# Conformer tail: last convolution chunk moved to the other accumulator banks, finer layer-norm hand-off, and parameter and weight-split work reordered

A Trainium2 kernel in raw Bass, reviewed for correctness before it was run.

## The reference

~~~python
import math
import jax, jax.numpy as jnp
from jax import lax
import numpy as np
D_MODEL = 2048
BATCH = 1
SEQ = 256
DEPTH = 2
N_MIXERS = 2
RMS_EPS = 1e-6
LN_EPS = 1e-5
CONV_WIDTH = 31
DA_HEADS = 8
DA_HEAD_DIM = D_MODEL // (2 * DA_HEADS)
DA_V_DIM = 2 * DA_HEAD_DIM
ROPE_THETA = 500000.0
ROT_DIM = DA_HEAD_DIM // 4
Q_BLOCK = 128
D_FF = 5504
FFN_CONV_WIDTH = 3
N_CONF = (DEPTH + 1) // 2
N_ATTN = DEPTH // 2
kernel_name = "hybrid_conformer_diffattn_convffn"
def rms_norm(x, g):
    xf = x.astype(jnp.float32)
    y = xf * lax.rsqrt(jnp.mean(xf * xf, axis=-1, keepdims=True) + RMS_EPS)
    return y.astype(x.dtype) * g
def layer_norm(x, g, b):
    xf = x.astype(jnp.float32)
    mu = jnp.mean(xf, axis=-1, keepdims=True)
    var = jnp.mean(jnp.square(xf - mu), axis=-1, keepdims=True)
    y = (xf - mu) * lax.rsqrt(var + LN_EPS)
    return y.astype(x.dtype) * g + b
def causal_dwconv(x, w, b):
    k = w.shape[0]
    c = x.shape[-1]
    y = lax.conv_general_dilated(
        x, w[:, None, :].astype(x.dtype), window_strides=(1,),
        padding=[(k - 1, 0)], dimension_numbers=("NWC", "WIO", "NWC"),
        feature_group_count=c)
    return y + b
def partial_rope(x, positions):
    half = ROT_DIM // 2
    inv_freq = ROPE_THETA ** (-jnp.arange(half, dtype=jnp.float32) / half)
    ang = positions.astype(jnp.float32)[..., None] * inv_freq
    cos = jnp.cos(ang)[:, :, None, :]
    sin = jnp.sin(ang)[:, :, None, :]
    xr = x[..., :ROT_DIM].astype(jnp.float32)
    x1, x2 = xr[..., :half], xr[..., half:]
    rot = jnp.concatenate([x1 * cos - x2 * sin, x2 * cos + x1 * sin], axis=-1)
    return jnp.concatenate([rot.astype(x.dtype), x[..., ROT_DIM:]], axis=-1)
def conformer_conv(x, w_in, b_in, dw, dw_b, ln_g, ln_b, w_out, b_out):
    h = x @ w_in + b_in
    a, gate = jnp.split(h, 2, axis=-1)
    h = a * jax.nn.sigmoid(gate)
    h = causal_dwconv(h, dw, dw_b)
    h = jax.nn.silu(layer_norm(h, ln_g, ln_b))
    return h @ w_out + b_out
def diff_attention(x, positions, w_qkv, lq1, lk1, lq2, lk2, subln_g, w_o, layer_idx):
    b, s, _ = x.shape
    qkv = x @ w_qkv
    q, k, v = jnp.split(qkv, [2 * DA_HEADS * DA_HEAD_DIM, 4 * DA_HEADS * DA_HEAD_DIM], axis=-1)
    q = q.reshape(b, s, 2 * DA_HEADS, DA_HEAD_DIM)
    k = k.reshape(b, s, 2 * DA_HEADS, DA_HEAD_DIM)
    v = v.reshape(b, s, DA_HEADS, DA_V_DIM)
    q = partial_rope(q, positions) * (DA_HEAD_DIM ** -0.5)
    k = partial_rope(k, positions)
    lam_init = 0.8 - 0.6 * math.exp(-0.3 * layer_idx)
    lam = (jnp.exp(jnp.sum(lq1.astype(jnp.float32) * lk1.astype(jnp.float32)))
           - jnp.exp(jnp.sum(lq2.astype(jnp.float32) * lk2.astype(jnp.float32)))
           + lam_init)
    n_blk = s // Q_BLOCK
    q_blocks = q.reshape(b, n_blk, Q_BLOCK, 2 * DA_HEADS, DA_HEAD_DIM).transpose(1, 0, 2, 3, 4)
    key_idx = jnp.arange(s)
    neg = jnp.finfo(jnp.float32).min
    def one_block(args):
        qi, blk = args
        sc = jnp.einsum("bqhd,bkhd->bhqk", qi, k).astype(jnp.float32)
        q_idx = blk * Q_BLOCK + jnp.arange(Q_BLOCK)
        mask = key_idx[None, :] <= q_idx[:, None]
        sc = jnp.where(mask, sc, neg)
        p = jax.nn.softmax(sc, axis=-1).reshape(b, DA_HEADS, 2, Q_BLOCK, s)
        a = p[:, :, 0] - lam * p[:, :, 1]
        return jnp.einsum("bhqk,bkhe->bqhe", a.astype(v.dtype), v)
    o = lax.map(one_block, (q_blocks, jnp.arange(n_blk)))
    o = o.transpose(1, 0, 2, 3, 4).reshape(b, s, DA_HEADS, DA_V_DIM)
    o = rms_norm(o, subln_g) * (1.0 - lam_init)
    return o.reshape(b, s, DA_HEADS * DA_V_DIM) @ w_o
def conv_ffn(x, w_gate, w_up, dw, dw_b, w_down):
    g = causal_dwconv(x @ w_gate, dw, dw_b)
    return (jax.nn.silu(g) * (x @ w_up)) @ w_down
def setup_inputs(seed: int = 0) -> dict:
    key = jax.random.key(seed)
    ks = jax.random.split(key, 32)
    f32 = jnp.float32
    D, F = D_MODEL, D_FF
    def nrm(k, shape, scale):
        return jax.random.normal(k, shape, f32) * scale
    x = jax.random.normal(ks[0], (BATCH, SEQ, D), f32)
    positions = jnp.broadcast_to(jnp.arange(SEQ, dtype=jnp.int32)[None, :], (BATCH, SEQ))
    return {
        "x": x,
        "positions": positions,
        "norm_mix": 1.0 + nrm(ks[1], (DEPTH, D), 0.01),
        "norm_ffn": 1.0 + nrm(ks[2], (DEPTH, D), 0.01),
        "norm_final": 1.0 + nrm(ks[3], (D,), 0.01),
        "conv_w_in": nrm(ks[4], (N_CONF, D, 2 * D), D ** -0.5),
        "conv_b_in": nrm(ks[5], (N_CONF, 2 * D), 0.01),
        "conv_dw": nrm(ks[6], (N_CONF, CONV_WIDTH, D), CONV_WIDTH ** -0.5),
        "conv_dw_b": nrm(ks[7], (N_CONF, D), 0.01),
        "conv_ln_g": 1.0 + nrm(ks[8], (N_CONF, D), 0.01),
        "conv_ln_b": nrm(ks[9], (N_CONF, D), 0.01),
        "conv_w_out": nrm(ks[10], (N_CONF, D, D), D ** -0.5),
        "conv_b_out": nrm(ks[11], (N_CONF, D), 0.01),
        "attn_w_qkv": nrm(ks[12], (N_ATTN, D, 2 * DA_HEADS * DA_HEAD_DIM * 2 + DA_HEADS * DA_V_DIM), D ** -0.5),
        "attn_lq1": nrm(ks[13], (N_ATTN, DA_HEAD_DIM), 0.1),
        "attn_lk1": nrm(ks[14], (N_ATTN, DA_HEAD_DIM), 0.1),
        "attn_lq2": nrm(ks[15], (N_ATTN, DA_HEAD_DIM), 0.1),
        "attn_lk2": nrm(ks[16], (N_ATTN, DA_HEAD_DIM), 0.1),
        "attn_subln_g": 1.0 + nrm(ks[17], (N_ATTN, DA_V_DIM), 0.01),
        "attn_w_o": nrm(ks[18], (N_ATTN, DA_HEADS * DA_V_DIM, D), (DA_HEADS * DA_V_DIM) ** -0.5),
        "ffn_w_gate": nrm(ks[19], (DEPTH, D, F), D ** -0.5),
        "ffn_w_up": nrm(ks[20], (DEPTH, D, F), D ** -0.5),
        "ffn_dw": nrm(ks[21], (DEPTH, FFN_CONV_WIDTH, F), FFN_CONV_WIDTH ** -0.5),
        "ffn_dw_b": nrm(ks[22], (DEPTH, F), 0.01),
        "ffn_w_down": nrm(ks[23], (DEPTH, F, D), F ** -0.5),
    }
def reference(x, positions, norm_mix, norm_ffn, norm_final,
              conv_w_in, conv_b_in, conv_dw, conv_dw_b, conv_ln_g, conv_ln_b,
              conv_w_out, conv_b_out,
              attn_w_qkv, attn_lq1, attn_lk1, attn_lq2, attn_lk2, attn_subln_g, attn_w_o,
              ffn_w_gate, ffn_w_up, ffn_dw, ffn_dw_b, ffn_w_down):
    for i in range(DEPTH):
        h = rms_norm(x, norm_mix[i])
        j = i // N_MIXERS
        if i % N_MIXERS == 0:
            mix = conformer_conv(h, conv_w_in[j], conv_b_in[j], conv_dw[j], conv_dw_b[j],
                                 conv_ln_g[j], conv_ln_b[j], conv_w_out[j], conv_b_out[j])
        else:
            mix = diff_attention(h, positions, attn_w_qkv[j], attn_lq1[j], attn_lk1[j],
                                 attn_lq2[j], attn_lk2[j], attn_subln_g[j], attn_w_o[j], i)
        x = x + mix
        h = rms_norm(x, norm_ffn[i])
        x = x + conv_ffn(h, ffn_w_gate[i], ffn_w_up[i], ffn_dw[i], ffn_dw_b[i], ffn_w_down[i])
    return rms_norm(x, norm_final)
_drawn_inputs = setup_inputs
def setup_inputs(seed=0):
    import zlib
    import numpy as np
    out = dict(_drawn_inputs(seed))
    spreads = {}
    factors = {'norm_mix': 5.653,
     'norm_ffn': 6.009,
     'norm_final': 34.613,
     'conv_b_in': 5.719,
     'conv_ln_g': 5.95,
     'conv_ln_b': 5.543,
     'conv_b_out': 9.286,
     'attn_lq1': 64.0,
     'attn_lk1': 51.52,
     'attn_subln_g': 64.0,
     'ffn_dw_b': 8.0,
     'conv_dw_b': 6.0,
     'attn_lq2': 5.556,
     'attn_lk2': 6.058}
    for name, (base, spread) in spreads.items():
        noise = np.random.default_rng([zlib.crc32(name.encode()), seed]).standard_normal(out[name].shape)
        drawn = base * np.exp(spread * noise) if base else spread * noise
        out[name] = __import__('jax').numpy.asarray(drawn.astype(out[name].dtype))
    for name, factor in factors.items():
        out[name] = (out[name] * factor).astype(out[name].dtype)
    return out
~~~

## The kernel before

This version passed the check below.

Parts that the change does not touch are left out, as marked.

~~~python
from contextlib import ExitStack
import numpy as np
import concourse.bass as bass
from concourse import mybir
P = 128
F32 = mybir.dt.float32
F32R = mybir.dt.float32r
I32 = mybir.dt.int32
ALU = mybir.AluOpType
ACT = mybir.ActivationFunctionType
AX = mybir.AxisListType
HEADS = 8
ROPE_THETA = 500000.0
RMS_EPS = 1e-6
LN_EPS = 1e-5
LAMBDA_INIT = 0.8 - 0.6 * float(np.exp(-0.3))
X_PARTS = 4
STAGES = 4
PIECES = 4
BANKS = 4
BLOCK_TILES = 16
PI_INT = int("3243F6A8885A308D313198A2E03707344A4093822299F31D0082EFA98EC4E6C89", 16)
def two_pi_pieces(scale_log2, count=5, bits=13):
    top = PI_INT.bit_length()
    rest, out = PI_INT, []
# ... lines 26 to 75 left out
def trunk(nc, x_in, positions, norm_mix, norm_ffn, norm_final, conv_w_in, conv_b_in, conv_dw, conv_dw_b,
          conv_ln_g, conv_ln_b, conv_w_out, conv_b_out, attn_w_qkv, attn_lq1, attn_lk1, attn_lq2, attn_lk2,
          attn_subln_g, attn_w_o, ffn_w_gate, ffn_w_up, ffn_dw, ffn_dw_b, ffn_w_down, rope_rows, dft_rows, out):
    _, T, D = x_in.shape
    F = ffn_w_gate.shape[2]
    STACK = conv_dw.shape[0]
    TAPS = STACK // 3 - 1
    FTAPS = ffn_dw.shape[1]
    KD, KF, TB = D // P, F // P, T // P
    FPAD = FTAPS - 1
    HALF = (3 * (P + TAPS - 1) // 2 - 1) // 2
    ROWS = HALF + 1
    SCALE = float(P) ** -0.5
    ROT = 32
    assert T == 256 and TB == 2 and KD == 16 and D == HEADS * 2 * P and F % P == 0 and KF % 2 == 1
    WIDE = 4 * P
    KB = BLOCK_TILES // 4
    CH = D // WIDE
    ND = (KF + KB - 1) // KB
    NB = {"conv_in": KD // KB, "conv_out": KD // KB, "down0": ND, "v": KD // KB, "wo": KD // KB, "down1": ND}
    B, C = {}, {}
# ... lines 97 to 102 left out
    BLOCKS = blocks
    ORDER = {name: [(c, j) for c in range(2 * CH if name == "conv_in" else CH) for j in range(NB[name])] for name in NB}
# ... lines 105 to 108 left out
    ENDS = {name: {ORDER[name].index((c, NB[name] - 1)): c for c in range(CH)} for name in NB}
    SHORT = {B[name] + ND * c + ND - 1 for name in ("down0", "down1") for c in range(CH)}
# ... lines 111 to 114 left out
    CONSTS = 6
    TAP_TURNS = {6: (0, 1), 7: (2, 3, 4), 8: (5, 6, 7)}
# ... lines 117 to 119 left out
    GATE = {"up0": 0, "up1": KF}
    BATCH = 1
# ... lines 122 to 126 left out
    STAT = {name: n for n, name in enumerate(["input", "conv_out", "down0", "wo", "down1"])}
    with ExitStack() as ctx:
        def sb(name, shape, dt=F32, stack=ctx):
            return stack.enter_context(nc.sbuf_tensor("sb_" + name, shape, dt))
        def sem(name):
            return ctx.enter_context(nc.semaphore(name))
# ... lines 133 to 225 left out
        acc = ctx.enter_context(nc.psum_tensor("acc", [P, BANKS, 2 * T], F32))
        aux = ctx.enter_context(nc.psum_tensor("aux", [P, 4, 2 * T], F32))
# ... lines 228 to 280 left out
        def _(sp):
# ... lines 282 to 391 left out
            for b, scaled_rows, cols in pieces:
                sp.wait_ge(scaled_rows, 1)
                sp.dma_start(out_v[b][:, cols], resid[:, b, cols]).then_inc(stored, 16)
            sp.wait_ge(stored, 16 * len(pieces))
        @block.gpsimd
        def _(pool):
# ... lines 398 to 410 left out
            MAGIC = 1.5 * 2.0 ** 23
            PIECE_COUNT, SCALES = 5, (18, 9, 0)
# ... lines 413 to 435 left out
        def _(act):
            act.dma_start(rows_d[:, :], norm_mix.rearrange("l (c p) -> (l c) p", p=P)).then_inc(par_d_loaded, 16)
            act.dma_start(stage[:, 0, WIDE:2 * WIDE], conv_w_in[0][P:2 * P, D:D + WIDE]).then_inc(tile_landed[1], 16)
            def warm_up(func, at=0):
                nc.scalar.activation(warm[:, at:at + 1], const[:, 0:1], func)
            def hi(i, n, h):
                per, first = n
                size, off = columns(first)[h], h * columns(first)[0]
# ... lines 444 to 449 left out
                nc.scalar.activation(w_hi[:, (2 * first + h) % PIECES, 0:size],
                                     stage[:, first % STAGES, off:off + size], ACT.Copy).then_inc(hi_ready, 1)
            def hi_tile(q):
                act.wait_ge(tile_landed[q], 16)
                nc.scalar.activation(w_hi[:, 0, WIDE * q:WIDE * (q + 1)], stage[:, 0, WIDE * q:WIDE * (q + 1)],
                                     ACT.Copy).then_inc(hi_ready if q else first_hi, 1)
            def copy_corr(i, base_block, block_n, chunk_n, corr_n):
                act.wait_ge(pieces_done, 2 * 4 * i + 2 * (base_block + block_n) + 2)
                nc.scalar.activation(corr[:, chunk_n % BANKS, :], acc[:, chunk_n % BANKS, T:2 * T],
                                     ACT.Copy).then_inc(corr_ready, 1)
            def operand(i, dst, src, scale, oper):
                nc.scalar.activation(dst, src, ACT.Copy, scale=scale).then_inc(operand_hi, 1)
            def squares(n, c, unit0):
                for b in range(TB):
# ... lines 464 to 471 left out
            def x_hi(q, part=range(4)):
                for k in [4 * q + f for f in part]:
                    act.wait_ge(x_turned, k + 1)
                    operand(0, normed[:, k, 0:T], aux[:, k % BANKS, 0:T], par_d[:, k:k + 1], 0)
            def x_squares(q):
                for b in range(TB):
# ... lines 478 to 485 left out
            def glu_hi(c):
                for b in range(TB):
                    act.wait_ge(glu_ready, TB * c + b + 1)
                    if c:
                        act.wait_ge(forward_done, 4 * (c - 1) + 2 * b + 2)
                    nc.scalar.activation(glu_op[:, b, 0, :], value_t[b], ACT.Copy).then_inc(glu_high, 1)
            def prod_hi(c, b):
                if c:
                    if b == 0:
                        act.wait_ge(source_done, c)
                    else:
                        act.wait_ge(inverse_done, TB * c)
                for m in range(2):
                    act.wait_ge(prod_ready, 4 * c + 2 * b + m + 1)
                    if b == 0 and m == 0:
                        act.wait_ge(dw_bias_loaded, 16 * TB * (c + 1))
                    nc.scalar.activation(prod_op[0:ROWS, b, m, 0, :], prod[0:ROWS, 2 * b + m, :], ACT.Copy).then_inc(prod_high, 1)
            def keep_conv(c, b, banks):
                act.wait_ge(inverse_done, TB * c + b + 1)
                if (c, b) == (CH - 1, TB - 1):
                    act.wait_ge(conv_measured, TB * CH)
                nc.scalar.activation(conv[:, b, WIDE * c:WIDE * (c + 1)], banks[:, b, :], ACT.Copy).then_inc(conv_kept, 1)
            def taps_hi():
                act.wait_ge(taps_loaded, 16)
                act.wait_ge(dft_loaded, 16)
                nc.scalar.activation(kern_op[:, :, :], dft_in[0:STACK, 6:8, :], ACT.Copy).then_inc(taps_high, 1)
                nc.scalar.activation(taps_op[:, :], rows_t[:, :], ACT.Copy).then_inc(taps_high, 1)
            def keep_taps(n):
                act.wait_ge(taps_turned, n + 1)
                nc.scalar.activation(tap_rows[0:HALF, n % 2, WIDE * (n // 2):WIDE * (n // 2 + 1)],
                                     aux[0:HALF, n % BANKS, :], ACT.Copy).then_inc(taps_kept, 1)
            act.wait_ge(par_kept, 1)
            act.wait_ge(const_ready, 3)
            warm_up(ACT.Square)
            for q in range(2):
                x_hi(0, [q])
                hi_tile(q)
            x_hi(0, [2, 3])
            hi(0, (0, 0), 1)
            x_hi(1)
            hi(0, (0, 1), 0)
            hi(0, (0, 1), 1)
            for at in range(len(ORDER["conv_in"]) - 1):
                c, j = divmod(at, 8)
                hi(0, (0, at + 2), 0)
                if at in (2, 3):
                    x_squares(2 * (at - 2))
                    x_squares(2 * (at - 2) + 1)
# ... lines 534 to 540 left out
                if 0 < c < CH - 1 and j == 6:
                    for b in range(TB):
                        keep_conv(c - 1, b, aux)
                if at == 7:
                    act.wait_ge(dft_loaded, 16)
                    nc.scalar.activation(dft_hi[:, :, :], dft_in[:, 0:6, :], ACT.Copy).then_inc(dft_high, 1)
                if c > 0 and j == 0:
                    glu_hi(c - 1)
                if c > 0 and j in (3, 4):
                    prod_hi(c - 1, j - 3)
                hi(0, (0, at + 2), 1)
                if at < 2:
                    x_hi(at + 2)
# ... lines 554 to 558 left out
                    nc.scalar.activation(cos_t[:, :], cos_t[:, :], ACT.Sin, bias=const[0:ROT, 2:3],
                                         scale=-1.0).then_inc(angle_acted, 1)
                    nc.scalar.activation(sin_t[:, :], sin_t[:, :], ACT.Sin, scale=rope_c[:, 1:2]).then_inc(angle_acted, 1)
            last = CH - 1
            glu_hi(last)
            keep_conv(last - 1, 0, acc)
            prod_hi(last, 0)
            keep_conv(last - 1, 1, acc)
            prod_hi(last, 1)
            keep_conv(last, 0, aux)
            hi(0, (0, B["conv_out"] + 1), 0)
            warm_up(ACT.Sqrt)
            for b in range(TB):
                act.wait_ge(ln_ready, b + 1)
                nc.scalar.activation(ln_root[:, b:b + 1], ln_mean[:, b, 1:2], ACT.Sqrt,
                                     bias=const[:, 1:2]).then_inc(ln_rooted, 1)
            keep_conv(last, 1, aux)
            warm_up(ACT.Silu, 1)
            def norm_quarter(q):
                for k in range(4 * q, 4 * q + 4):
                    act.wait_ge(ln_turned, k + 1)
                    if k >= BANKS:
                        act.wait_ge(operand_ready, OPER["norm"] + k - BANKS + 1)
                    nc.scalar.activation(corr[:, k % BANKS, :], aux[:, k % BANKS, 0:T], ACT.Silu,
                                         bias=par_c[:, KD + k:KD + k + 1], scale=par_c[:, k:k + 1]).then_inc(ln_silu, 1)
                    act.wait_ge(ln_silu, k + 1)
                    nc.scalar.activation(conv_op[:, k, 0:T], corr[:, k % BANKS, :], ACT.Copy).then_inc(operand_hi, 1)
            norm_quarter(0)
            hi(0, (0, B["conv_out"] + 1), 1)
            def norm_hi(n, c, gain):
                for f in range(4):
                    k = 4 * c + f
                    act.wait_ge(resid_turned, 4 * CH * (n - 1) + k + 1)
                    operand(0, normed[:, k, 0:T], aux[:, f, 0:T], par_d[:, gain * KD + k:gain * KD + k + 1], 0)
            def project(name, gain, ahead=2, norm=None):
                n, ends = STAT[name], ENDS[name]
                for at in range(CH * NB[name]):
                    m = B[name] + at
# ... lines 597 to 601 left out
                    if ahead <= at + 2 and m + 2 < BLOCKS:
                        hi(0, (0, m + 2), 0)
                    if before is not None and gain is not None:
                        norm_hi(n, before, gain)
                    if ahead <= at + 2 and m + 2 < BLOCKS:
                        hi(0, (0, m + 2), 1)
                    if at == CH * NB[name] - 2:
                        warm_up(ACT.Sqrt)
# ... lines 610 to 616 left out
            def up_turn(i, name, layer, first=None, pairs=2):
                for e in range(pairs):
                    n = B[name] + 2 * e
                    f = 2 * i + e
                    hi(i, (4, n + 2), 0)
                    copy_corr(i, B[name], 2 * e, C[name] + 2 * e, 0)
                    if e == 1:
                        hidden_high(i, name, 0)
                    elif first is None:
                        hidden_high(i - 1, name, 1)
                    hi(i, (4, n + 2), 1)
                    hi(i, (4, n + 3), 0)
                    act.wait_ge(gate_ready, GATE[name] + 2 * i + e + 1)
                    nc.scalar.activation(acted[:, e, :], scaled[:, e, :], ACT.Silu,
                                         bias=par_f[:, layer, bass.ds(FTAPS * KF + f, 1)]).then_inc(gate_acted, 1)
                    copy_corr(i, B[name], 2 * e + 1, C[name] + 2 * e + 1, 0)
                    hi(i, (4, n + 3), 1)
            def up(name, layer, before):
                up_turn(0, name, layer, before)
# ... lines 636 to 643 left out
            def exps(i):
                for e in range(2):
                    for b in range(TB):
                        if e == 0 and b == 0:
                            act.wait_ge(biased, i)
                        lo, up_ = (0, P) if b == 0 else (P, 3 * P)
                        nc.scalar.activation(expo[:, e, lo:up_], score[:, e, lo:up_], ACT.Exp,
                                             bias=biases[:, 2 * e + b:2 * e + b + 1], scale=SCALE,
                                             accum_out=sums[:, 2 * e + b:2 * e + b + 1]).then_inc(exped, 1)
            def keep_probs(i):
                act.wait_ge(prob_turned, i)
                nc.scalar.activation(probs_t[:, i - 1, :], aux[:, 2, 0:3 * P], ACT.Copy).then_inc(prob_kept, 1)
            def qk_turn(i, before):
                for j in range(4):
# ... lines 658 to 715 left out
            for b in range(TB):
# ... lines 717 to 723 left out
                if b == 0:
                    act.wait_ge(rms_ready, len(STAT))
                    act.wait_ge(gained, TB * (CH - 1))
                    rows = resid[:, 0, 0:D - WIDE]
                    nc.scalar.activation(rows, rows, ACT.Copy, scale=row_scale[:, n, 0:1]).then_inc(row_scaled[0], 1)
                else:
                    act.wait_ge(rms_ready, len(STAT) + 1)
                    rows = resid[:, 1, D - 2 * WIDE:D - WIDE]
                    nc.scalar.activation(rows, rows, ACT.Copy, scale=row_scale[:, n, 1:2]).then_inc(third_scaled, 1)
        @block.vector
        def _(dve):
            own = Steps(dve, dve_step)
            def lo(i, n, h):
                per, first = n
                size, off = columns(first)[h], h * columns(first)[0]
# ... lines 739 to 742 left out
            def chunk_sum(dst, i, chunk_n, corr_n):
# ... lines 744 to 746 left out
                dve.wait_ge(evacuated, 4 * i + chunk_n + 1 + BANKS)
            def low_part(dst, src, scale, count):
                dve.wait_ge(operand_hi, count)
                nc.vector.scalar_tensor_tensor(out=dst[:, T:2 * T], in0=src, scalar=scale,
                                               in1=dst[:, 0:T].bitcast(F32), op0=ALU.mult,
# ... lines 752 to 771 left out
            nc.vector.memset(const[:, 2:3], float(np.pi / 2)).then_inc(const_ready, 1)
            def keep(n, dst, src):
                dve.wait_ge(par_turned, n + 1)
                nc.vector.tensor_copy(dst, src).then_inc(par_kept, 1)
            dve.wait_ge(consts_ready, CONSTS)
            keep(0, par_d[:, 0:2 * KD], acc[:, 0, 0:2 * KD])
            dve.wait_ge(par_kept, 1)
            def lo_tile(q):
                if q:
                    dve.wait_ge(hi_ready, 1)
                else:
                    dve.wait_ge(first_hi, 1)
                cols = slice(WIDE * q, WIDE * (q + 1))
                nc.vector.tensor_tensor(w_lo[:, 0, cols], stage[:, 0, cols], w_hi[:, 0, cols].bitcast(F32),
                                        ALU.subtract).then_inc(lo_ready if q else first_lo, 1)
            def x_lo(q, part=range(4)):
                for k in [4 * q + f for f in part]:
                    low_part(normed[:, k, :], aux[:, k % BANKS, 0:T], par_d[:, k:k + 1], OPER["x"] + k + 1)
            def keep_gate(c):
                dve.wait_ge(in_rows_loaded, 16 * 2 * (c + 1))
                dve.wait_ge(pieces_done, 2 * (8 * c + 4))
                for b in range(TB):
                    nc.vector.scalar_tensor_tensor(out=gate_t[b], in0=acc[:, b, :], scalar=row_scale[:, 0, b:b + 1],
                                                   in1=in_rows[:, c % 2, 0, :], op0=ALU.mult,
                                                   op1=ALU.add).then_inc(evacuated, 1)
            def glu(c):
                for b in range(TB):
                    if c == CH - 1 and b == 0:
                        dve.wait_ge(rows_done, 1)
                    else:
                        dve.wait_ge(pieces_done, 2 * (8 * c + 8))
                    nc.vector.scalar_tensor_tensor(out=value_t[b], in0=acc[:, TB + b, :], scalar=row_scale[:, 0, b:b + 1],
                                                   in1=in_rows[:, c % 2, 1, :], op0=ALU.mult,
                                                   op1=ALU.add).then_inc(evacuated, 1)
# ... lines 806 to 821 left out
                    nc.vector.tensor_tensor(prod[0:HALF, 2 * b + m, :], aux[0:HALF, 2 * b + m, :],
                                            tap_rows[0:HALF, m, WIDE * c:WIDE * (c + 1)],
                                            ALU.mult).then_inc(prod_ready, 1)
            def prod_lo(c, b):
                for m in range(2):
                    dve.wait_ge(prod_high, 4 * c + 2 * b + m + 1)
                    nc.vector.tensor_tensor(prod_op[0:ROWS, b, m, 1, :], prod[0:ROWS, 2 * b + m, :],
                                            prod_op[0:ROWS, b, m, 0, :].bitcast(F32),
                                            ALU.subtract).then_inc(prod_split, 1)
            def measure_conv(c, b):
                if (c, b) == (CH - 1, TB - 1):
                    dve.wait_ge(inverse_done, TB * CH)
                    src = aux[:, b, :]
                else:
                    dve.wait_ge(conv_kept, TB * c + b + 1)
                    src = conv[:, b, WIDE * c:WIDE * (c + 1)]
                nc.vector.bn_stats(ln_sum[:, b, c, :], src).then_inc(conv_measured, 1)
            def taps_lo():
                dve.wait_ge(taps_high, 2)
                nc.vector.tensor_tensor(kern_op[64:STACK, :, :], dft_in[64:STACK, 6:8, :],
                                        kern_op[64:STACK, :, :].bitcast(F32), ALU.subtract).then_inc(taps_ready, 1)
                nc.vector.tensor_tensor(taps_op[32:64, :], rows_t[32:64, :], taps_op[32:64, :].bitcast(F32),
                                        ALU.subtract).then_inc(taps_ready, 1)
            def norm_split(k):
                dve.wait_ge(operand_hi, OPER["norm"] + k + 1)
                nc.vector.tensor_tensor(conv_op[:, k, T:2 * T], corr[:, k % BANKS, :],
                                        conv_op[:, k, 0:T].bitcast(F32), ALU.subtract).then_inc(operand_ready, 1)
            own.turn(0, 1 + 3)
            for q in range(2):
                x_lo(0, [q])
                lo_tile(q)
            x_lo(0, [2, 3])
            lo(0, (0, 0), 1)
            x_lo(1)
            lo(0, (0, 1), 0)
            lo(0, (0, 1), 1)
            for at in range(len(ORDER["conv_in"]) - 1):
                c, j = divmod(at, 8)
                lo(0, (0, at + 2), 0)
                if at == X_PARTS:
                    row_squares(STAT["input"])
                    taps_lo()
                    row_scales(STAT["input"], True)
                if j == 4:
                    keep_gate(c)
                if c > 0 and j == 0:
                    glu(c - 1)
                if c > 0 and j in (3, 4):
                    multiply(c - 1, j - 3)
                    prod_lo(c - 1, j - 3)
                if 0 < c < CH - 1 and j == 6:
                    for b in range(TB):
                        measure_conv(c - 1, b)
                if at != 9:
                    lo(0, (0, at + 2), 1)
                if at < 2:
                    x_lo(at + 2)
                if at == 5:
                    nc.vector.memset(prod[:, :, :], 0.0).then_inc(prod_cleared, 1)
                if at == 7:
                    dve.wait_ge(dft_high, 1)
                    nc.vector.tensor_tensor(dft_lo[:, :, :], dft_in[:, 0:6, :], dft_hi[:, :, :].bitcast(F32),
                                            ALU.subtract).then_inc(dft_ready, 1)
                if at == 9:
                    keep(1, par_c[:, :], aux[:, 1, 0:2 * KD + 2])
                    nc.vector.tensor_copy(par_d[:, 2 * KD:4 * KD], aux[:, 1, 2 * T - 2 * KD:2 * T])
                    dve.wait_ge(par_turned, 3)
                    for k in range(FTAPS + 1):
                        ins = nc.vector.tensor_copy(par_f[:, :, k * KF:(k + 1) * KF],
                                                    aux[:, 0, k * 2 * KF:(k + 1) * 2 * KF
                                                        ].rearrange("p (l f) -> p l f", l=2))
                    ins.then_inc(par_kept, 1)
                    dve.wait_ge(par_kept, 3)
                    own.mark(nc.vector.tensor_scalar(subln[:, :], par_c[:, 2 * KD:2 * KD + 2], 1.0 - LAMBDA_INIT, None,
                                                     ALU.mult))
                    lo(0, (0, at + 2), 1)
                if at == 6:
                    dve.wait_ge(lam_loaded, 64)
                    own.mark(nc.vector.tensor_tensor(lam_prod[:, :, :], lam_rows[:, 0:2, :], lam_rows[:, 2:4, :], ALU.mult))
                    own.wait()
                    nc.vector.tensor_reduce(lam_sum[:, 0:2], lam_prod[:, :, :], AX.X, ALU.add).then_inc(lam_summed, 1)
                if at == 7:
                    dve.wait_ge(lam_exped, 1)
                    own.mark(nc.vector.tensor_tensor(lam_neg[:, :], lam_exp[:, 1:2], lam_exp[:, 0:1], ALU.subtract))
                    own.wait()
                    own.mark(nc.vector.tensor_scalar(lam_neg[:, :], lam_neg[:, :], LAMBDA_INIT, None, ALU.subtract))
                if at == 14:
                    dve.wait_ge(angle_ready, 1)
# ... lines 910 to 917 left out
            for b in range(TB):
                measure_conv(last, b)
                dve.wait_ge(conv_measured, TB * last + b + 1)
                nc.vector.bn_aggr(ln_mean[:, b, :], ln_sum[:, b, :, :]).then_inc(ln_ready, 1)
            own.done()
            own.turn(0, TB)
            for b in range(TB):
                dve.wait_ge(ln_rooted, b + 1)
                own.mark(nc.vector.reciprocal(ln_root[:, b:b + 1], ln_root[:, b:b + 1]))
            for q in range(CH):
                for b in range(TB):
                    if q == 0:
                        own.wait(b + 1)
                    elif q == CH - 1:
                        dve.wait_ge(conv_kept, TB * last + b + 1)
                    cols = conv[:, b, WIDE * q:WIDE * (q + 1)]
                    nc.vector.tensor_scalar(cols, cols, ln_mean[:, b, 0:1], ln_root[:, b:b + 1], ALU.subtract,
                                            ALU.mult).then_inc(ln_scaled, 1)
                if q == 1:
                    for k in range(2):
                        norm_split(k)
                    lo(0, (0, B["conv_out"] + 1), 0)
                if q == 2:
                    for k in range(2, 4):
                        norm_split(k)
                    lo(0, (0, B["conv_out"] + 1), 1)
            own.done()
            def norm_quarter(q):
# ... lines 946 to 954 left out
            def evict(name, c, at):
                dve.wait_ge(pieces_done, 2 * (B[name] + at + 1))
                for b in range(TB):
                    cols = resid[:, b, WIDE * c:WIDE * (c + 1)]
                    unit = C[name] + TB * c + b
                    nc.vector.tensor_tensor(cols, acc[:, unit % BANKS, :], cols, ALU.add).then_inc(evacuated, 1)
            def norm_low(name, c, gain):
                for f in range(4):
                    k = 4 * c + f
                    low_part(normed[:, k, :], aux[:, f, 0:T], par_d[:, gain * KD + k:gain * KD + k + 1],
                             OPER[name] + k + 1)
            def regain(c):
                dve.wait_ge(gain_loaded, 16)
                dve.wait_ge(squared, TB * (CH * STAT["down1"] + c + 1))
                for b in range(TB):
                    cols = resid[:, b, WIDE * c:WIDE * (c + 1)]
                    nc.vector.tensor_tensor(cols, cols, gain_rows[:, WIDE * c:WIDE * (c + 1)],
                                            ALU.mult).then_inc(gained, 1)
            def project(name, gain, bias=False, ahead=2, norm=None):
# ... lines 974 to 976 left out
                for at in range(CH * NB[name]):
# ... lines 978 to 981 left out
                    if ahead <= at + 2 and m + 2 < BLOCKS:
                        lo(0, (0, m + 2), 0)
                    if before is not None and gain is not None:
                        norm_low(name, before, gain)
                    if at in ends and (gain is not None or ends[at] < CH - 1):
                        evict(name, ends[at], at)
                    if ahead <= at + 2 and m + 2 < BLOCKS:
                        lo(0, (0, m + 2), 1)
                    if gain is None and at - 2 in ends:
                        regain(ends[at - 2])
# ... lines 992 to 1119 left out
            MAXIMA, COMBINE = 2 + 4, 2 + 2
# ... lines 1121 to 1193 left out
            def last_rows(b):
# ... lines 1195 to 1199 left out
                unit = C["down1"] + TB * (CH - 1) + b
                nc.vector.tensor_tensor(cols, acc[:, unit % BANKS, :], cols, ALU.add).then_inc(evacuated, 1)
            def last_scale(b):
                dve.wait_ge(squared, TB * (CH * n + CH - 1) + b + 1)
# ... lines 1204 to 1223 left out
        def _(pe):
            def block_mm(i, blocks_per_turn, block_n, chunk_n, operand, arrivals=(), halfway=None):
# ... lines 1226 to 1228 left out
                for h in range(2):
# ... lines 1230 to 1233 left out
                    for q in range(0, KD // 2, 2):
                        for p in (q, q + 1):
                            for tile, count in arrivals:
                                if tile == k + p:
                                    pe.wait_ge(operand_ready, count)
                            high_product(bank, slot, p, operand, k + p, k + p == 0)
                        for p in (q, q + 1):
# ... lines 1241 to 1249 left out
            def wide_block(name, at, operand, tiles, arrivals=(), halfway=None, between=None):
# ... lines 1251 to 1255 left out
                for h in range(2):
# ... lines 1257 to 1261 left out
                    for q in range(columns(n)[h] // WIDE):
# ... lines 1263 to 1267 left out
                        for tile, count in arrivals:
                            if tile == k:
                                pe.wait_ge(operand_ready, count)
                        wide = slice(WIDE * q, WIDE * (q + 1))
                        for b in range(TB):
# ... lines 1273 to 1321 left out
            def stat(n):
# ... lines 1323 to 1326 left out
                ins.then_inc(stat_ready, 1)
            def turn_rows(bank, at, src, rows):
                return nc.tensor.transpose(aux[:, bank, at:at + rows], src, ident[0:rows, 0:rows])
            def keep_clock(out, count):
                for _ in range(count):
                    nc.tensor.matmul(out, ones[:, :], ident[:, :], start=True, stop=True)
            pe.wait_ge(consts_ready, 3)
            keep_clock(acc[:, 3, 0:P], 5)
            def turn_x(q, part=range(4)):
                pe.wait_ge(x_first if q == 0 and 0 in part else x_loaded[q], 16)
# ... lines 1337 to 1352 left out
            def turn_params():
                pe.wait_ge(taps_kept, 2 * CH)
                pe.wait_ge(par_c_loaded, 16 * 4)
                turn_rows(1, 2 * T - 2 * KD, rows_n[:, :], 2 * KD)
                turn_rows(1, 0, rows_c[:, :], 2 * KD + 2).then_inc(par_turned, 1)
                pe.wait_ge(par_f_loaded, 16 * 4)
                for k in range(FTAPS + 1):
                    ins = turn_rows(0, k * 2 * KF, rows_f[:, k, :], 2 * KF)
                ins.then_inc(par_turned, 1)
            def triple(out, stationary, moving, begin, end):
                (s_hi, s_lo), (m_hi, m_lo) = stationary, moving
                nc.tensor.matmul(out, s_hi, m_hi, start=begin, stop=False)
                nc.tensor.matmul(out, s_hi, m_lo, start=False, stop=False)
                return nc.tensor.matmul(out, s_lo, m_hi, start=False, stop=end)
            def forward(c, rows=range(TB)):
                if c == 0:
                    pe.wait_ge(dft_ready, 1)
                    pe.wait_ge(par_kept, 3)
                elif c < CH - 1:
                    pe.wait_ge(conv_kept, TB * c)
                for b in rows:
                    pe.wait_ge(glu_split, TB * c + b + 1)
                    for m in range(2):
                        triple(aux[0:HALF, 2 * b + m, :], (dft_hi[:, m, 0:HALF], dft_lo[:, m, 0:HALF]),
                               (glu_op[:, b, 0, :], glu_op[:, b, 1, :]), True, True).then_inc(forward_done, 1)
            def inverse(c, banks):
                for b in range(TB):
                    for source in range(b + 1):
                        for m in range(2):
                            at = 2 + 2 * (b - source) + m
                            pe.wait_ge(prod_split, 4 * c + 2 * source + m + 1)
                            ins = triple(banks[:, b, :], (dft_hi[0:ROWS, at, :], dft_lo[0:ROWS, at, :]),
                                         (prod_op[0:ROWS, source, m, 0, :], prod_op[0:ROWS, source, m, 1, :]),
                                         source == 0 and m == 0, source == b and m == 1)
                        if b and source == 0:
                            ins.then_inc(source_done, 1)
                    ins.then_inc(inverse_done, 1)
            pe.wait_ge(par_d_loaded, 16)
            nc.tensor.transpose(acc[:, 0, 0:2 * KD], rows_d[:, :], ident[0:2 * KD, 0:2 * KD]).then_inc(par_turned, 1)
            turn_x(0, [0, 1])
            keep_clock(acc[:, 3, 0:P], 6)
            pe.wait_ge(par_kept, 1)
            def start_x(at, k):
                if at == 0 and k == 1:
# ... lines 1397 to 1399 left out
            for at in range(len(ORDER["conv_in"])):
# ... lines 1401 to 1408 left out
                elif 0 < c < CH - 1 and j == 5:
                    halfway = lambda: inverse(c - 1, aux)
                if at == len(ORDER["conv_in"]) - 1:
                    rows_first("conv_in", at, [at], normed, KD)
                    break
                wide_block("conv_in", at, normed, KD, [(k, OPER["x"] + k + 1) for k in range(KD)] if at < 4 else (),
                           halfway, start_x)
            pe.wait_ge(evacuated, BANKS + C["conv_out"] - TB)
            forward(CH - 1, [0])
            inverse(CH - 2, acc)
            forward(CH - 1, [1])
            inverse(CH - 1, aux)
            keep_clock(aux[:, 3, 0:P], 9)
            def turn_norm(q):
                pe.wait_ge(ln_scaled, TB * (q + 1))
                for k in range(4 * q, 4 * q + 4):
                    if q:
                        pe.wait_ge(ln_silu, k + 1 - BANKS)
                    for b in range(TB):
                        ins = nc.tensor.transpose(aux[:, k % BANKS, b * P:(b + 1) * P], conv[:, b, k * P:(k + 1) * P],
                                                  ident[:, :])
                    ins.then_inc(ln_turned, 1)
            def next_norm(at, k):
                if at % 2 == 1 and at < 2 * CH - 1 and k == 1:
                    turn_norm(at // 2 + 1)
            pe.wait_ge(conv_kept, TB * CH)
            turn_norm(0)
            project("conv_out", conv_op, KD, [(k, OPER["norm"] + k + 1) for k in range(KD)], next_norm)
            def up(name, before):
                arrivals = [(0, OPER[name] - 4)] + [(KD - 4 + f, OPER[name] - 3 + f) for f in range(4)]
                block_mm(0, 4, B[name], C[name], normed, arrivals, lambda: turn_resid(before, CH - 1))
                block_mm(0, 4, B[name] + 1, C[name] + 1, normed, halfway=lambda: stat(STAT[before]))
                for j in range(2, 4):
                    block_mm(0, 4, B[name] + j, C[name] + j, normed)
                with pe.Fori(1, KF // 2) as i:
# ... lines 1444 to 1478 left out
            def v_block(i, j):
# ... lines 1480 to 1482 left out
                for h in range(2):
                    pe.wait_ge(lo_ready, 2 * first + h + 1)
                    slot = (2 * first + h) % PIECES
                    for q in range(2):
                        k = 4 * j + 2 * h + q
                        wide = slice(4 * P * q, 4 * P * (q + 1))
                        for b in range(TB):
                            bank = (C["v"] + 2 * i + b) % BANKS
                            high, low = normed[:, k, b * P:(b + 1) * P], normed[:, k, T + b * P:T + (b + 1) * P]
                            nc.tensor.matmul(acc[:, bank, :], high, w_hi[:, slot, wide], start=k == 0, stop=False)
                            nc.tensor.matmul(acc[:, bank, :], high, w_lo[:, slot, wide], start=False, stop=False)
                            ins = nc.tensor.matmul(acc[:, bank, :], low, w_hi[:, slot, wide], start=False,
                                                   stop=k == KD - 1)
                    ins.then_inc(pieces_done, 1)
# ... lines 1497 to 1542 left out
_OUT = (1, 256, 2048)
_NAMES = ["x", "positions", "norm_mix", "norm_ffn", "norm_final", "conv_w_in", "conv_b_in", "conv_dw", "conv_dw_b",
          "conv_ln_g", "conv_ln_b", "conv_w_out", "conv_b_out", "attn_w_qkv", "attn_lq1", "attn_lk1", "attn_lq2",
          "attn_lk2", "attn_subln_g", "attn_w_o", "ffn_w_gate", "ffn_w_up", "ffn_dw", "ffn_dw_b", "ffn_w_down"]
def kernel(**inputs):
# ... lines 1548 to 1553 left out
    arrays["in_rope_rows"] = np.stack([np.tile(frequency, 2), np.repeat([-1.0, 1.0], half)], 1).astype(np.float32)
# ... lines 1555 to 1559 left out
    args = [nc.dram_tensor(k, a.shape, mybir.dt.from_np(a.dtype), kind="ExternalInput").ap()
            for k, a in arrays.items()]
    out = nc.dram_tensor("out_dram", _OUT, F32, kind="ExternalOutput").ap()
# ... lines 1563 to 1566 left out
~~~

## The change

The change shortens the path from the depthwise convolution into the output projection. The last inverse transform goes to `acc` banks 2 and 3, so `aux` is free for the normalised transposes. The first quarter is scaled in two pieces and turned as each arrives, and the last `keep_conv` copy moves behind the first SiLU quarter. The parameter copies run one block earlier on the vector engine, and the second half of the first weight block is split before x tiles 2 and 3.

~~~diff
--- before.py
+++ after.py
@@ -499,13 +499,13 @@
                     act.wait_ge(prod_ready, 4 * c + 2 * b + m + 1)
                     if b == 0 and m == 0:
                         act.wait_ge(dw_bias_loaded, 16 * TB * (c + 1))
                     nc.scalar.activation(prod_op[0:ROWS, b, m, 0, :], prod[0:ROWS, 2 * b + m, :], ACT.Copy).then_inc(prod_high, 1)
-            def keep_conv(c, b, banks):
+            def keep_conv(c, b, banks, at_bank=0):
                 act.wait_ge(inverse_done, TB * c + b + 1)
                 if (c, b) == (CH - 1, TB - 1):
                     act.wait_ge(conv_measured, TB * CH)
-                nc.scalar.activation(conv[:, b, WIDE * c:WIDE * (c + 1)], banks[:, b, :], ACT.Copy).then_inc(conv_kept, 1)
+                nc.scalar.activation(conv[:, b, WIDE * c:WIDE * (c + 1)], banks[:, at_bank + b, :], ACT.Copy).then_inc(conv_kept, 1)
             def taps_hi():
                 act.wait_ge(taps_loaded, 16)
                 act.wait_ge(dft_loaded, 16)
                 nc.scalar.activation(kern_op[:, :, :], dft_in[0:STACK, 6:8, :], ACT.Copy).then_inc(taps_high, 1)
@@ -519,10 +519,10 @@
             warm_up(ACT.Square)
             for q in range(2):
                 x_hi(0, [q])
                 hi_tile(q)
+            hi(0, (0, 0), 1)
             x_hi(0, [2, 3])
-            hi(0, (0, 0), 1)
             x_hi(1)
             hi(0, (0, 1), 0)
             hi(0, (0, 1), 1)
             for at in range(len(ORDER["conv_in"]) - 1):
@@ -564,16 +564,15 @@
             keep_conv(last - 1, 0, acc)
             prod_hi(last, 0)
             keep_conv(last - 1, 1, acc)
             prod_hi(last, 1)
-            keep_conv(last, 0, aux)
+            keep_conv(last, 0, acc, TB)
             hi(0, (0, B["conv_out"] + 1), 0)
             warm_up(ACT.Sqrt)
             for b in range(TB):
                 act.wait_ge(ln_ready, b + 1)
                 nc.scalar.activation(ln_root[:, b:b + 1], ln_mean[:, b, 1:2], ACT.Sqrt,
                                      bias=const[:, 1:2]).then_inc(ln_rooted, 1)
-            keep_conv(last, 1, aux)
             warm_up(ACT.Silu, 1)
             def norm_quarter(q):
                 for k in range(4 * q, 4 * q + 4):
                     act.wait_ge(ln_turned, k + 1)
@@ -583,8 +582,9 @@
                                          bias=par_c[:, KD + k:KD + k + 1], scale=par_c[:, k:k + 1]).then_inc(ln_silu, 1)
                     act.wait_ge(ln_silu, k + 1)
                     nc.scalar.activation(conv_op[:, k, 0:T], corr[:, k % BANKS, :], ACT.Copy).then_inc(operand_hi, 1)
             norm_quarter(0)
+            keep_conv(last, 1, acc, TB)
             hi(0, (0, B["conv_out"] + 1), 1)
             def norm_hi(n, c, gain):
                 for f in range(4):
                     k = 4 * c + f
@@ -827,12 +827,24 @@
                     dve.wait_ge(prod_high, 4 * c + 2 * b + m + 1)
                     nc.vector.tensor_tensor(prod_op[0:ROWS, b, m, 1, :], prod[0:ROWS, 2 * b + m, :],
                                             prod_op[0:ROWS, b, m, 0, :].bitcast(F32),
                                             ALU.subtract).then_inc(prod_split, 1)
+            def keep_params():
+                keep(1, par_c[:, :], aux[:, 1, 0:2 * KD + 2])
+                nc.vector.tensor_copy(par_d[:, 2 * KD:4 * KD], aux[:, 1, 2 * T - 2 * KD:2 * T])
+                dve.wait_ge(par_turned, 3)
+                for k in range(FTAPS + 1):
+                    ins = nc.vector.tensor_copy(par_f[:, :, k * KF:(k + 1) * KF],
+                                                aux[:, 0, k * 2 * KF:(k + 1) * 2 * KF
+                                                    ].rearrange("p (l f) -> p l f", l=2))
+                ins.then_inc(par_kept, 1)
+                dve.wait_ge(par_kept, 3)
+                own.mark(nc.vector.tensor_scalar(subln[:, :], par_c[:, 2 * KD:2 * KD + 2], 1.0 - LAMBDA_INIT, None,
+                                                 ALU.mult))
             def measure_conv(c, b):
                 if (c, b) == (CH - 1, TB - 1):
                     dve.wait_ge(inverse_done, TB * CH)
-                    src = aux[:, b, :]
+                    src = acc[:, TB + b, :]
                 else:
                     dve.wait_ge(conv_kept, TB * c + b + 1)
                     src = conv[:, b, WIDE * c:WIDE * (c + 1)]
                 nc.vector.bn_stats(ln_sum[:, b, c, :], src).then_inc(conv_measured, 1)
@@ -849,10 +861,10 @@
             own.turn(0, 1 + 3)
             for q in range(2):
                 x_lo(0, [q])
                 lo_tile(q)
+            lo(0, (0, 0), 1)
             x_lo(0, [2, 3])
-            lo(0, (0, 0), 1)
             x_lo(1)
             lo(0, (0, 1), 0)
             lo(0, (0, 1), 1)
             for at in range(len(ORDER["conv_in"]) - 1):
@@ -871,31 +883,19 @@
                     prod_lo(c - 1, j - 3)
                 if 0 < c < CH - 1 and j == 6:
                     for b in range(TB):
                         measure_conv(c - 1, b)
-                if at != 9:
-                    lo(0, (0, at + 2), 1)
+                if at == 8:
+                    keep_params()
+                lo(0, (0, at + 2), 1)
                 if at < 2:
                     x_lo(at + 2)
                 if at == 5:
                     nc.vector.memset(prod[:, :, :], 0.0).then_inc(prod_cleared, 1)
                 if at == 7:
                     dve.wait_ge(dft_high, 1)
                     nc.vector.tensor_tensor(dft_lo[:, :, :], dft_in[:, 0:6, :], dft_hi[:, :, :].bitcast(F32),
                                             ALU.subtract).then_inc(dft_ready, 1)
-                if at == 9:
-                    keep(1, par_c[:, :], aux[:, 1, 0:2 * KD + 2])
-                    nc.vector.tensor_copy(par_d[:, 2 * KD:4 * KD], aux[:, 1, 2 * T - 2 * KD:2 * T])
-                    dve.wait_ge(par_turned, 3)
-                    for k in range(FTAPS + 1):
-                        ins = nc.vector.tensor_copy(par_f[:, :, k * KF:(k + 1) * KF],
-                                                    aux[:, 0, k * 2 * KF:(k + 1) * 2 * KF
-                                                        ].rearrange("p (l f) -> p l f", l=2))
-                    ins.then_inc(par_kept, 1)
-                    dve.wait_ge(par_kept, 3)
-                    own.mark(nc.vector.tensor_scalar(subln[:, :], par_c[:, 2 * KD:2 * KD + 2], 1.0 - LAMBDA_INIT, None,
-                                                     ALU.mult))
-                    lo(0, (0, at + 2), 1)
                 if at == 6:
                     dve.wait_ge(lam_loaded, 64)
                     own.mark(nc.vector.tensor_tensor(lam_prod[:, :, :], lam_rows[:, 0:2, :], lam_rows[:, 2:4, :], ALU.mult))
                     own.wait()
@@ -923,15 +923,15 @@
             own.turn(0, TB)
             for b in range(TB):
                 dve.wait_ge(ln_rooted, b + 1)
                 own.mark(nc.vector.reciprocal(ln_root[:, b:b + 1], ln_root[:, b:b + 1]))
-            for q in range(CH):
+            for q, first, count in ((0, 0, 2), (0, 2, 2), *((q, 4 * q, 4) for q in range(1, CH))):
                 for b in range(TB):
-                    if q == 0:
+                    if first == 0:
                         own.wait(b + 1)
                     elif q == CH - 1:
                         dve.wait_ge(conv_kept, TB * last + b + 1)
-                    cols = conv[:, b, WIDE * q:WIDE * (q + 1)]
+                    cols = conv[:, b, P * first:P * (first + count)]
                     nc.vector.tensor_scalar(cols, cols, ln_mean[:, b, 0:1], ln_root[:, b:b + 1], ALU.subtract,
                                             ALU.mult).then_inc(ln_scaled, 1)
                 if q == 1:
                     for k in range(2):
@@ -1374,15 +1374,15 @@
                     pe.wait_ge(glu_split, TB * c + b + 1)
                     for m in range(2):
                         triple(aux[0:HALF, 2 * b + m, :], (dft_hi[:, m, 0:HALF], dft_lo[:, m, 0:HALF]),
                                (glu_op[:, b, 0, :], glu_op[:, b, 1, :]), True, True).then_inc(forward_done, 1)
-            def inverse(c, banks):
+            def inverse(c, banks, at_bank=0):
                 for b in range(TB):
                     for source in range(b + 1):
                         for m in range(2):
                             at = 2 + 2 * (b - source) + m
                             pe.wait_ge(prod_split, 4 * c + 2 * source + m + 1)
-                            ins = triple(banks[:, b, :], (dft_hi[0:ROWS, at, :], dft_lo[0:ROWS, at, :]),
+                            ins = triple(banks[:, at_bank + b, :], (dft_hi[0:ROWS, at, :], dft_lo[0:ROWS, at, :]),
                                          (prod_op[0:ROWS, source, m, 0, :], prod_op[0:ROWS, source, m, 1, :]),
                                          source == 0 and m == 0, source == b and m == 1)
                         if b and source == 0:
                             ins.then_inc(source_done, 1)
@@ -1416,13 +1416,18 @@
             pe.wait_ge(evacuated, BANKS + C["conv_out"] - TB)
             forward(CH - 1, [0])
             inverse(CH - 2, acc)
             forward(CH - 1, [1])
-            inverse(CH - 1, aux)
+            inverse(CH - 1, acc, TB)
             keep_clock(aux[:, 3, 0:P], 9)
             def turn_norm(q):
-                pe.wait_ge(ln_scaled, TB * (q + 1))
+                if q:
+                    pe.wait_ge(ln_scaled, 2 * TB + TB * q)
+                if q == 1:
+                    pe.wait_ge(conv_kept, TB * CH)
                 for k in range(4 * q, 4 * q + 4):
+                    if k in (0, 2):
+                        pe.wait_ge(ln_scaled, TB * (k // 2 + 1))
                     if q:
                         pe.wait_ge(ln_silu, k + 1 - BANKS)
                     for b in range(TB):
                         ins = nc.tensor.transpose(aux[:, k % BANKS, b * P:(b + 1) * P], conv[:, b, k * P:(k + 1) * P],
@@ -1430,9 +1435,9 @@
                     ins.then_inc(ln_turned, 1)
             def next_norm(at, k):
                 if at % 2 == 1 and at < 2 * CH - 1 and k == 1:
                     turn_norm(at // 2 + 1)
-            pe.wait_ge(conv_kept, TB * CH)
+            pe.wait_ge(conv_kept, TB * CH - 1)
             turn_norm(0)
             project("conv_out", conv_op, KD, [(k, OPER["norm"] + k + 1) for k in range(KD)], next_norm)
             def up(name, before):
                 arrivals = [(0, OPER[name] - 4)] + [(KD - 4 + f, OPER[name] - 3 + f) for f in range(4)]
~~~

## The check

The check is the build for the chip, then a run in the instruction-level simulator with its race detector on. The run must end, and the outputs must be finite and agree with the reference within bounds. The ways it can end:

A. it passes
B. a data race: two accesses to the same memory (SBUF, PSUM or DRAM) that nothing orders, a PSUM bank conflict among them
C. a semaphore race: a wait that different increments can meet, or an increment or clear that is not ordered with a wait and can change what the wait sees
D. deadlock or hang: instructions wait on each other for ever, whether the build finds the cycle, the simulator stops, or the run times out
E. NaN or inf turns up in an output or on the way
F. wrong values: finite, but they differ from the reference by more than the check allows
G. a read of memory that was never written or still holds another tile's data, or an access out of bounds
H. the build refuses the kernel: no space, an operand or instruction that the hardware rules do not allow, or a check of the builder such as low-precision accumulation
I. the chip stops the program with an error

## The review, before the run

Numbers used: CH=4, TB=2, BANKS=4, KD=16. Several bodies are elided, so some placements are inferred from visible lines.

**Start-up reorder.** ACT and DVE both move `hi/lo(0, (0, 0), 1)` ahead of tiles 2 and 3. `hi_ready` and `lo_ready` keep their order, with `hi_tile(1)` or `lo_tile(1)` giving 1 and the half giving 2. Nothing visible makes the half depend on x tiles 2 and 3. Safe.

**`keep_params` at trip 8.** It waits for `par_turned` 2 and 3 from `turn_params`. The old position suggests that PE runs `turn_params` halfway through block 9. PE needs `lo` of block 9, which DVE finished at trip 7. `taps_kept` 8 comes from ACT and does not need `lo` of block 10, half 1. `own.mark` order is unchanged (trips 6, 7, 7, then `subln`). `forward(0)` still waits `par_kept` 3. A hang needs a later `turn_params`, or a parameter load queued behind a later weight load.

**`ln_scaled`.** The increments reach 2, 4 (quarter 0), 6, 8, 10. The waits are 2 at k=0, 4 at k=2, then `2 * TB + TB * q` = 6, 8, 10. They match. The `q == 1` and `q == 2` actions still fire once each.

**ACT order.** `norm_quarter(0)` needs `ln_turned` 1 to 4, hence `ln_scaled` 4 and `conv_kept` 7. None of these needs `keep_conv(last, 1)`. DVE's last quarter waits `conv_kept` 8, which ACT reaches afterwards. No cycle.

**`acc` banks 2 and 3, on entry.** The wait `BANKS + C["conv_out"] - TB` covers only banks 0 and 1. However, `forward(CH - 1, [1])` waits `glu_split` 8, which follows both `glu(3)` reads. Safe.

**`aux`.** `inverse(3)` waits for the last `prod_split`, so the `multiply` reads are over before `keep_clock` and `turn_norm(0)` write. Safe.

**`acc` banks 2 and 3, on exit.** This place deserves the least trust.
- Bank 2 is read by `keep_conv(3, 0)`, which gives `conv_kept` 7. PE waits `TB * CH - 1` = 7. Safe.
- Bank 3 is read by `measure_conv(3, 1)`, which precedes `ln_ready`, `ln_scaled` and PE. Safe.
- Bank 3 is also read by ACT's `keep_conv(last, 1, acc, TB)`, now after `norm_quarter(0)`. Only `conv_kept` 8 announces it. PE waits for 8 only inside `turn_norm(1)`.

`next_norm` calls `turn_norm(at // 2 + 1)` at `at` = 1, 3, 5 and `k == 1`. Quarter q must therefore be needed first at block 2q. A column-major order would need quarter 1 at block 1, tile 0, before it is turned, and would hang. So `ORDER["conv_out"]` must alternate two column chunks: (0,0), (1,0), (0,1), (1,1) and so on.

Block 1 is thus the second chunk, whose units `C + 2` and `C + 3` are `acc` banks 2 and 3. Its tile 0 writes both banks with `start` set before the hook at `k == 1` reaches the `conv_kept` 8 wait.

The other waits do not close the gap:
- `evacuated` reached 20 at `glu(3)`.
- `lo_ready` for block 1, half 0, comes from `hi(…, 0)`, issued before the Sqrt warm-up.
- `operand_ready` for tiles 0 to 3 follows `norm_quarter(0)`, which precedes the copy on ACT.
- Only half 1 (tiles 2 and 3) depends on `hi(…, 1)`, which follows the copy.

PE's write of bank 3 and ACT's read of it are therefore unordered. The Trainium skill's PSUM page says that two engines on one bank and quadrant must be guarded by semaphore. Block 0's last matmuls probably give ACT time to finish, so values would likely be right, but a detector that follows semaphores would object. The old wait for `TB * CH` before `turn_norm(0)`, together with `aux` as source, ruled this out.

**Shapes and numerics.** The [P, 512] banks match, and the scaled slices cover columns 0:256, 256:512, then 512 each. The arithmetic is unchanged.

Chances: A 0.16, B 0.71, C 0.02, D 0.06, E 0.01, F 0.02, G 0.01, H 0.01, I 0.00.

Forecast: B

## The result

The version failed with a data race.

~~~text
PsumBankConflict: PSUM bank conflict (core 0): PE WRITE(acc) and the earlier Activation READ(acc) both use PSUM bank 3, partitions 0-31, and nothing orders them: the earlier instruction is Activation instruction #162 and engine PE is only synchronized with Activation instructions through #161. Two engines may not access one 2048-byte PSUM bank within the same 32-partition quadrant at the same time, reads included and whether or not their bytes overlap (here partitions 0-127 on Activation and 0-127 on PE): the bank is one single-ported RAM per partition and the hardware does not arbitrate. On trn2 the NEFF runs to completion and NRT reports TRAINIUM_NC_ERROR_TYPE_PSUM_COLLISION (NRT_EXEC_COMPLETED_WITH_ERR, code 1004), a colliding read can return corrupted data and a colliding Activation or DVE write is mostly dropped; measured for every pairing of a PE write, an Activation read or write and a DVE read or write in one block, clean across quadrants and across banks. Order the two with a semaphore wait, or put them on different banks. (neuron-cc's scheduler fences such pairs, in a pass concourse does not run; Tile serializes the accesses to each PSUM bank.)
Prior Instruction I-1044 : ACT Activation wait:S[conv_measured]>=8 out=[dt.float32@sb_conv_set+3584:[[4096, 128], [1, 512]]] in=[dt.float32@acc_set+1536:[[2048, 128], [1, 512]], 0, 1, 0] func=ActivationFunctionType.Copy  update:S[conv_kept]++1
Current Instruction I-5692 :  PE Matmult out=[dt.float32@acc_set+1536:[[2048, 128], [1, 512]]] in=[dt.float32r@sb_w_hi_set+2048:[[4096, 128], [1, 512]], dt.float32r@sb_conv_op_set+128:[[8192, 128], [1, 128]]] start_tensor_calc=True stop_tensor_calc=False tile_size=(128, 128) tile_position=(0, 0) 
~~~

## The repair

A later version passed the same check. Against the failing version:

~~~diff
--- before.py
+++ after.py
@@ -1416,30 +1416,30 @@
             pe.wait_ge(evacuated, BANKS + C["conv_out"] - TB)
             forward(CH - 1, [0])
             inverse(CH - 2, acc)
             forward(CH - 1, [1])
             inverse(CH - 1, acc, TB)
             keep_clock(aux[:, 3, 0:P], 9)
             def turn_norm(q):
                 if q:
                     pe.wait_ge(ln_scaled, 2 * TB + TB * q)
-                if q == 1:
-                    pe.wait_ge(conv_kept, TB * CH)
                 for k in range(4 * q, 4 * q + 4):
                     if k in (0, 2):
                         pe.wait_ge(ln_scaled, TB * (k // 2 + 1))
                     if q:
                         pe.wait_ge(ln_silu, k + 1 - BANKS)
                     for b in range(TB):
                         ins = nc.tensor.transpose(aux[:, k % BANKS, b * P:(b + 1) * P], conv[:, b, k * P:(k + 1) * P],
                                                   ident[:, :])
                     ins.then_inc(ln_turned, 1)
             def next_norm(at, k):
+                if at == 1 and k == 0:
+                    pe.wait_ge(conv_kept, TB * CH)
                 if at % 2 == 1 and at < 2 * CH - 1 and k == 1:
                     turn_norm(at // 2 + 1)
             pe.wait_ge(conv_kept, TB * CH - 1)
             turn_norm(0)
             project("conv_out", conv_op, KD, [(k, OPER["norm"] + k + 1) for k in range(KD)], next_norm)
             def up(name, before):
                 arrivals = [(0, OPER[name] - 4)] + [(KD - 4 + f, OPER[name] - 3 + f) for f in range(4)]
                 block_mm(0, 4, B[name], C[name], normed, arrivals, lambda: turn_resid(before, CH - 1))
                 block_mm(0, 4, B[name] + 1, C[name] + 1, normed, halfway=lambda: stat(STAT[before]))
~~~

## Which parts matter

Each of these was run through the same check:

- only the part of the repair at lines 1425 to 1426 (from `if q == 1:`) of the failing version: failed with a data race, as before
- only the part of the repair at lines 1437 to 1437 (from `if at % 2 == 1 and at < 2 * CH - 1 and k == 1:`) of the failing version: passed the check

## Why

The fault lies between ACT's copy of the last convolution chunk for `b` = 1 and PE's first output-projection matmul into the same PSUM bank.

Three edits meet here. The last inverse now goes to `inverse(CH - 1, acc, TB)`, so `b` = 1 sits in `acc` bank 2 + 1 = 3. ACT evacuates it with `keep_conv(last, 1, acc, TB)`, which now stands after `norm_quarter(0)`. PE's wait before `turn_norm(0)` fell from `TB * CH` = 8 to `TB * CH - 1` = 7.

`conv_kept` reaches 8 only when this copy completes. In the failing version PE first waits for 8 inside `turn_norm(1)`. `next_norm` makes that call at `at` = 1 and `k == 1`, after the block's tile 0.

The message fits this count:
- **ACT side.** The instruction waits `conv_measured` >= 8 and writes `sb_conv_set+3584`. That is 2048 + 3 × 512, so `b` = 1 and `c` = 3. Its source `acc_set+1536` is 3 × 512, bank 3.
- **PE side.** The matmul writes `acc_set+1536` with `start_tensor_calc=True`. Its stationary operand `sb_conv_op_set+128` is tile 0, `b` = 1, high part.
- **The block.** Its weights at `sb_w_hi_set+2048` are slot 2, with 1024 elements per slot. ACT's last loop trip splits block 30 + 2 = 32, and the next split named is `B["conv_out"] + 1`, so that block is 33. Block 33, half 0, has slot (2 × 33) % 4 = 2, which agrees with `at` = 1.

PE had synchronised with ACT through #161, and the copy is #162. In ACT's code the activation just before the copy is the last `operand_hi` copy of `norm_quarter(0)`. It reaches PE through `norm_split` and `operand_ready`. For block 1, half 0, ACT wrote the high part before the Sqrt warm-up and DVE writes the low part just after `norm_split(1)`, so `lo_ready` carries nothing of ACT later than #161. No wait reached the copy itself.

The previous version had neither condition. Its source was `aux`, and PE waited for `TB * CH` before `turn_norm(0)`.

In the repair, the added lines `if at == 1 and k == 0:` and `pe.wait_ge(conv_kept, TB * CH)` are the cure. Run alone, that part passed. The wait puts the end of ACT's read before PE's first write of bank 3 in the projection, so the order is real and the check is not merely quietened. It closes no cycle: ACT reaches the copy after `norm_quarter(0)`, whose `ln_turned` values PE gives in `turn_norm(0)`, before the projection starts.

Deleting `if q == 1:` and its wait cures nothing. Run alone, it failed as before. With the new wait one tile earlier in the same block, the old one is redundant, and the full repair passed without it.

The start-up reorder, `keep_params`, the split first quarter and the `ln_scaled` counts all remain in the passing version.

Much of the body of `wide_block` and all of PE's `project` are left out. That the hook runs before the tile's matmuls is inferred from the partial run that passed. Whether the simulated values were wrong is not shown, because the check stopped at the conflict.

## On a chip

It can do harm on a chip: the Trainium skill's PSUM page says a TensorE write that meets a ScalarE read in one bank and quadrant raises `PSUM_COLLISION`, ends the run with status 1004 and mostly gives the reader wrong data. If PE ran ahead without a same-time clash, the code shows that ACT would copy projection sums into `conv` in place of the convolution. Whether the two overlap in time on a chip is not shown; only the missing order is.

## The review in hindsight

The review named the fault and the letter. The deciding step was to ask which signal announces each reader of bank 3, and then where PE first waits for it: "Only `conv_kept` 8 announces it. PE waits for 8 only inside `turn_norm(1)`." It then put tile 0 of block 1 before the `k == 1` hook and ruled out `evacuated`, `lo_ready` and `operand_ready` one by one. The tool's tile, bank and weight slot bear this out.

One step, though right, rested on inference. "must alternate two column chunks" was reasoned from the hook and the hang that the other order would cause. The printed `ORDER` comprehension reads chunk by chunk, and the review did not set its inference against that line or say that a left-out line must alter it. The inference held: slot 2 in the message fits block 33, while under the printed order the second chunk would begin at block 36, slot 0.

## What to carry to other kernels

When a buffer moves to another PSUM bank or its evacuating copy moves later, list every reader of the bank and find the wait that puts each one before the next writer's first instruction. A wait that stands one tile after that first write does not order it, even inside the same block. When a wait's count is lowered by one, name the access that the missing increment announced and find where it is waited for instead.
